# A change to a kernel

A Trainium2 kernel in raw Bass. Each change is traced through the code before it is run; then its result is given, and at the end why.

## The inputs

From the reference program:

~~~python
D_MODEL = 1024
BATCH = 1
SEQ = 256
DEPTH = 1
RET_HEADS = 4
RET_QK_DIM = 128
RET_V_DIM = 256
RET_CHUNK = 128
ROPE_BASE = 10000.0
MOBA_HEADS = 8
MOBA_HEAD_DIM = 128
MOBA_BLOCK = 256
MOBA_TOPK = 3
MOBA_Q_CHUNK = 16
D_FF = 2816
CONV_WIDTH = 3
NORM_EPS = 1e-6
RET_QK = RET_HEADS * RET_QK_DIM
RET_V = RET_HEADS * RET_V_DIM
MOBA_W = MOBA_HEADS * MOBA_HEAD_DIM
IN_SPLITS = (RET_QK, RET_QK, RET_V, RET_V, MOBA_W, MOBA_W, MOBA_W)
D_IN = RET_QK * 2 + RET_V * 2 + MOBA_W * 3
kernel_name = "hybrid_retention_moba_convffn"
_drawn_inputs = setup_inputs
def setup_inputs(seed: int = 0) -> dict:
    key = jax.random.key(seed)
    ks = jax.random.split(key, 18)
    f32 = jnp.float32
    def nrm(k, shape, fan_in):
        return jax.random.normal(k, shape, f32) * (fan_in ** -0.5)
    def gain(k, shape):
        return 1.0 + 0.02 * jax.random.normal(k, shape, f32)
    def small(k, shape):
        return 0.02 * jax.random.normal(k, shape, f32)
    L = DEPTH
    return {
        "x": jax.random.normal(ks[0], (BATCH, SEQ, D_MODEL), f32),
        "attn_norm": gain(ks[1], (L, D_MODEL)),
        "w_in": nrm(ks[2], (L, D_MODEL, D_IN), D_MODEL),
        "ret_norm_gain": gain(ks[3], (L, RET_V)),
        "ret_norm_bias": small(ks[4], (L, RET_V)),
        "moba_q_gain": gain(ks[5], (L, MOBA_HEAD_DIM)),
        "moba_k_gain": gain(ks[6], (L, MOBA_HEAD_DIM)),
        "w_ret_o": nrm(ks[7], (L, RET_V, D_MODEL), RET_V),
        "w_moba_o": nrm(ks[8], (L, MOBA_W, D_MODEL), MOBA_W),
        "w_gate": nrm(ks[9], (L, D_MODEL, 2 * D_MODEL), D_MODEL),
        "b_gate": small(ks[10], (L, 2 * D_MODEL)),
        "w_out": nrm(ks[11], (L, D_MODEL, D_MODEL), D_MODEL),
        "ffn_norm": gain(ks[12], (L, D_MODEL)),
        "w_up": nrm(ks[13], (L, D_MODEL, 2 * D_FF), D_MODEL),
        "conv_w": nrm(ks[14], (L, CONV_WIDTH, 2 * D_FF), CONV_WIDTH),
        "conv_b": small(ks[15], (L, 2 * D_FF)),
        "w_down": nrm(ks[16], (L, D_FF, D_MODEL), D_FF),
    }
def setup_inputs(seed=0):
    import zlib
    import numpy as np
    out = dict(_drawn_inputs(seed))
    spreads = {}
    factors = {'attn_norm': 3.532,
     'ret_norm_gain': 8.0,
     'ret_norm_bias': 8.0,
     'moba_q_gain': 8.0,
     'moba_k_gain': 8.0,
     'b_gate': 8.0,
     'ffn_norm': 12.365,
     'conv_b': 12.013}
    for name, (base, spread) in spreads.items():
        noise = np.random.default_rng([zlib.crc32(name.encode()), seed]).standard_normal(out[name].shape)
        drawn = base * np.exp(spread * noise) if base else spread * noise
        out[name] = __import__('jax').numpy.asarray(drawn.astype(out[name].dtype))
    for name, factor in factors.items():
        out[name] = (out[name] * factor).astype(out[name].dtype)
    return out
~~~

## The kernel

This version passes the check below. Parts that the changes do not touch are left out, as marked.

~~~python
import math
import numpy as np
import concourse.bass as bass
from concourse import mybir
from contextlib import ExitStack
P = 128
SEQ, D = 256, 1024
NT = SEQ // P
KT = D // P
RET_HEADS, RET_QK, RET_V = 4, 128, 256
MOBA_HEADS, HEAD = 8, 128
D_FF = 2816
EPS = 1e-6
BLOCK_COLS = 512
HALF_ELEMS = 2048
SLOTS = 4
UP_COLS = 256
UP_BLOCKS = D_FF // UP_COLS
DOWN_HALVES = D_FF // P // 2
WARM_UP = 17, 6
QK_SCALE = 1.0 / math.sqrt(HEAD)
MASKED = -3.0e38
(V_R0, V_R1, Q_R, K_R, G_R0, G_R1, Q_M0, Q_M1, K_M0, K_M1, V_M0, V_M1,
 GATE_R0, GATE_R1, RET_O0, RET_O1, GATE_M0, GATE_M1, MOBA_O0, MOBA_O1,
 OUT0, OUT1, UP0) = range(23)
DOWN_FIRST_HALF = 2 * (UP0 + UP_BLOCKS)
HALVES = DOWN_FIRST_HALF + DOWN_HALVES
UNITS = {}
for _name, _count in (("h", 4), ("ret_scores", 4), ("ret_out", 4), ("q_m0", 2), ("ret_t0", 2),
                      ("q_m1", 2), ("ret_t1", 2), ("k_m0", 2), ("k_m1", 2), ("scores0", 4), ("scores1", 4),
                      ("probs0", 4), ("moba_out0", 2), ("probs1", 4), ("moba_out1", 2), ("h2", 4)):
    UNITS[_name] = (sum(c for _, c in UNITS.values()), _count)
def unit(name, j):
    return UNITS[name][0] + j
COL_Q_GAIN, COL_K_GAIN, COL_RET_GAIN, COL_RET_BIAS, COL_GATE_BIAS, COL_CONV = 0, 1, 2, 10, 18, 34
CONV_COLS = 16 * UP_BLOCKS
COLS = COL_CONV + CONV_COLS
def hybrid_layer(nc, x, weights, gain_rows, cols, ident_in, mask_in, rotary_in, decay_in, out):
    f32 = mybir.dt.float32
    f32r = mybir.dt.float32r
    ALU = mybir.AluOpType
    ACT = mybir.ActivationFunctionType
    x_view = x.rearrange("(t p) d -> p t d", p=P)
    out_view = out.rearrange("(t p) d -> p t d", p=P)
    with ExitStack() as ctx:
        def sb(name, shape, dt=f32):
            return ctx.enter_context(nc.sbuf_tensor(name, shape, dt))
        def sem(name):
            return ctx.enter_context(nc.semaphore(name))
        raw = [sb(f"w_raw{r}", [P, HALF_ELEMS]) for r in range(SLOTS)]
        w_hi = [sb(f"w_hi{r}", [P, HALF_ELEMS], f32r) for r in range(SLOTS)]
        w_lo = [sb(f"w_lo{r}", [P, HALF_ELEMS], f32r) for r in range(SLOTS)]
        h_hi = sb("h_hi", [P, KT, SEQ], f32r)
        h_lo = sb("h_lo", [P, KT, SEQ], f32r)
        a_hi = sb("a_hi", [P, D_FF // P, SEQ], f32r)
        a_lo = sb("a_lo", [P, D_FF // P, SEQ], f32r)
        area = sb("area", [P, 8192])
        xs = sb("xs", [P, 2048])
        ys = sb("ys", [P, 2048])
        ident = sb("ident", [P, P])
        mask = sb("mask", [P, 2 * P])
        col = sb("col", [P, COLS])
        ss_x = sb("ss_x", [P, 2])
        inv_x = sb("inv_x", [P, 2])
# ... lines 65 to 84 left out
        v_r = area[:, 4096:6144].rearrange("p (t d) -> p t d", t=NT)
# ... lines 86 to 90 left out
        gain_row = area[:, 5120:6144]
        PAD = 2
        u_in = area[:, 0:2 * 4 * (PAD + SEQ)].rearrange("p (b m s) -> p b m s", b=2, m=4)
        conv = area[:, 2064:2064 + 2048].rearrange("p (b m s) -> p b m s", b=2, m=4)
        discard = a_hi[:, 2 * KT:2 * KT + 4, :].rearrange("p k (i c) -> p (k i) c", c=P)
        prod = area[:, 6144:7168].rearrange("p (b m s) -> p b m s", b=2, m=2)
        x_tok = xs[:, :].rearrange("p (t d) -> p t d", t=NT)
        y_tok = ys[:, :].rearrange("p (t d) -> p t d", t=NT)
        qn = xs[:, :].rearrange("p (b t d) -> p b t d", b=2, t=NT)
        ret_probs = xs[:, 0:1536].rearrange("p (h s) -> p h s", h=4)
        probs = [xs[:, 0:1536].rearrange("p (h s) -> p h s", h=4),
                 ys[:, 0:1536].rearrange("p (h s) -> p h s", h=4)]
        merged = ys[:, :].rearrange("p (k s) -> p k s", k=KT)
        bank = [ctx.enter_context(nc.psum_tensor(f"bank{i}", [P, 512], f32)) for i in range(8)]
        raw_loaded = [sem(f"raw_loaded{r}") for r in range(SLOTS)]
        raw_start = sem("raw_start")
        hi_ready = sem("hi_ready")
        lo_ready = sem("lo_ready")
        piece_hi = sem("piece_hi")
        piece_lo = sem("piece_lo")
        half_used = sem("half_used")
        bank_read = [sem(f"bank_read{s}") for s in range(2)]
        unit_made = sem("unit_made")
        unit_read = [sem(f"unit_read{k}") for k in range(4)]
        x_loaded = [sem(f"x_loaded{t}") for t in range(NT)]
        gain_loaded = sem("gain_loaded")
        ident_loaded = sem("ident_loaded")
        rotary_loaded = sem("rotary_loaded")
        tables_loaded = sem("tables_loaded")
        x_again = sem("x_again")
        gain2_loaded = sem("gain2_loaded")
        zeros_ready = sem("zeros_ready")
        sums_x = [sem(f"sums_x{t}") for t in range(NT)]
        inv_x_ready = sem("inv_x_ready")
        xn_ready = sem("xn_ready")
        h_hi_ready = sem("h_hi_ready")
        rot_ready = sem("rot_ready")
        gn_stats_ready = sem("gn_stats_ready")
        gn_rstd_ready = sem("gn_rstd_ready")
        sums_qk = sem("sums_qk")
# ... lines 131 to 156 left out
        pool_step = sem("pool_step")
        def ubank(u):
            return bank[4 + u % 4]
        def wait_unit_read(eng, u):
            eng.wait_ge(unit_read[u % 4], u // 4 + 1)
        def wait_bank_read(eng, b, j):
            eng.wait_ge(bank_read[b % 2], 2 * (b // 2) + j + 1)
        def block_bank(b, j):
            return bank[2 * (b % 2) + j]
        block = ctx.enter_context(nc.Block())
        @block.sync
        def _(sp):
            for t in range(NT):
                sp.dma_start(x_tok[:, t, :], x_view[:, t, :]).then_inc(x_loaded[t], 16)
            for c in range(2):
                part = slice(c * HALF_ELEMS // 2, (c + 1) * HALF_ELEMS // 2)
                sp.dma_start(raw[0][:, part], weights[0, :, part]).then_inc(raw_loaded[0] if c else raw_start, 16)
            for r in range(1, SLOTS):
                sp.dma_start(raw[r][:, :], weights[r]).then_inc(raw_loaded[r], 16)
            ROUNDS = (HALVES - SLOTS) // SLOTS
            with sp.Fori(0, ROUNDS) as i:
                for r in range(SLOTS):
                    sp.wait_ge(lo_ready, i * SLOTS + (r + 1))
                    sp.dma_start(raw[r][:, :], weights[i * SLOTS + (r + SLOTS)]).then_inc(raw_loaded[r], 16)
            for n in range(SLOTS * (ROUNDS + 1), HALVES):
                sp.wait_ge(lo_ready, n - SLOTS + 1)
                sp.dma_start(raw[n % SLOTS][:, :], weights[n]).then_inc(raw_loaded[n % SLOTS], 16)
            for t in range(NT):
                for n in range(2):
                    sp.wait_ge(out_ready, 2 * t + n + 1)
                    sp.dma_start(out_view[:, t, 512 * n:512 * n + 512],
                                 y_tok[:, t, 512 * n:512 * n + 512]).then_inc(stored, 16)
            sp.wait_ge(stored, 16 * 4)
        @block.gpsimd
        def _(pool):
            done = [0]
            def step(ins):
                done[0] += 1
                ins.then_inc(pool_step, 1)
                pool.wait_ge(pool_step, done[0])
            def inv_sqrt(dst, src, factor, width):
                step(nc.gpsimd.tensor_scalar(dst, src, factor, EPS, ALU.mult, ALU.add))
                return nc.gpsimd.tensor_tensor(dst, dst, neg_half[:, 0:width], ALU.pow)
            step(nc.gpsimd.memset(neg_half[:, :], -0.5))
            for t in range(NT):
                pool.wait_ge(sums_x[t], 1)
                inv_sqrt(inv_x[:, t:t + 1], ss_x[:, t:t + 1], 1.0 / D, 1).then_inc(inv_x_ready, 1)
            pool.wait_ge(gn_stats_ready, 1)
            inv_sqrt(gn_rstd[:, :], gn_mv[:, :, 1], 1.0, 8).then_inc(gn_rstd_ready, 1)
            for q in range(4):
                pool.wait_ge(sums_qk, 2 * (q + 1))
                inv_sqrt(inv_qk[:, q, :], ss_qk[:, q, :], 1.0 / HEAD, 8).then_inc(inv_qk_ready, 1)
            pool.wait_ge(unit_made, unit("probs0", 3) + 1)
            pool.dma_start(x_tok, x_view).then_inc(x_again, 16)
            pool.dma_start(gain_row, gain_rows[1:2, :].partition_broadcast(P)).then_inc(gain2_loaded, 16)
            pool.wait_ge(sums_x2, 2)
            step(nc.gpsimd.tensor_scalar(inv_x2[:, :], ss_x2[:, 0:NT], 1.0 / D, EPS, ALU.mult, ALU.add))
            for t in range(NT):
                pool.wait_ge(sums_x2, 3 + t)
                step(nc.gpsimd.tensor_scalar(inv_x2[:, t:t + 1], ss_x2[:, NT + t:NT + t + 1], 1.0 / D,
                                             inv_x2[:, t:t + 1], ALU.mult, ALU.add))
                nc.gpsimd.tensor_tensor(inv_x2[:, t:t + 1], inv_x2[:, t:t + 1], neg_half[:, 0:1], ALU.pow)\
                    .then_inc(inv_x2_ready, 1)
        @block.tensor
        def _(pe):
            mm = nc.tensor.matmul
            def wait_bank_free(b):
                if b >= 2:
                    wait_bank_read(pe, b - 2, 1)
            def start_unit(name, j):
                u = unit(name, j)
                if u >= 4:
                    wait_unit_read(pe, u - 4)
                return ubank(u)
            def token_half(out_banks, n, tiles, first, last, order=None, chunk0=None, before=None):
                hi = w_hi[n % SLOTS][:, :].rearrange("p (k c) -> p k c", k=4)
                lo = w_lo[n % SLOTS][:, :].rearrange("p (k c) -> p k c", k=4)
                pairs = order or [(kk, t) for kk in range(4) for t in range(NT)]
                for kk, t in pairs:
                    if before and t == 0:
                        before(kk)
                    k = tiles[kk]
                    s_hi = h_hi[:, k, P * t:P * t + P]
                    s_lo = h_lo[:, k, P * t:P * t + P]
                    o = out_banks[t][:, :]
                    mm(o, s_hi, hi[:, kk, :], start=(first and kk == 0), stop=False)
                    mm(o, s_hi, lo[:, kk, :], start=False, stop=False)
                    ins = mm(o, s_lo, hi[:, kk, :], start=False, stop=(last and kk == 3))
                    if chunk0 is not None and (kk, t) == (3, 0):
                        ins.then_inc(chunk0, 1)
                return ins
            def token_block(b):
                for h in range(2):
                    n = 2 * b + h
                    def quarter_split(kk):
                        if h == 0 and kk == 2:
                            h_transposes(1)
                        if kk < 3:
                            pe.wait_ge(piece_lo, 3 * n + kk + 1)
                        else:
                            pe.wait_ge(lo_ready, n + 1)
                    if b == 0:
                        for t in range(NT):
                            wait_unit_read(pe, unit("h", 2 * h + t))
                    else:
                        pe.wait_ge(lo_ready, n + 1)
                    if h == 0:
                        wait_bank_free(b)
                    token_half([block_bank(b, t) for t in range(NT)], n, range(4 * h, 4 * h + 4), h == 0, h == 1,
                               before=quarter_split if b == 0 else None).then_inc(half_used, 1)
            def channel_half(banks, slot, r_hi, r_lo, h):
                hi = w_hi[slot][:, :].rearrange("p (k c) -> p k c", k=4)
                lo = w_lo[slot][:, :].rearrange("p (k c) -> p k c", k=4)
                for m in range(4):
                    o = banks[m // 2][:, SEQ * (m % 2):SEQ * (m % 2) + SEQ]
                    for kk in range(4):
                        k = 4 * h + kk
                        s_hi, s_lo = hi[:, kk, P * m:P * m + P], lo[:, kk, P * m:P * m + P]
                        mm(o, s_hi, r_hi[:, k, :], start=(k == 0 and m % 2 == 0), stop=False)
                        mm(o, s_hi, r_lo[:, k, :], start=False, stop=False)
                        ins = mm(o, s_lo, r_hi[:, k, :], start=False, stop=(k == KT - 1 and m % 2 == 1))
                return ins
            def channel_block(b, r_hi, r_lo):
                for h in range(2):
                    n = 2 * b + h
                    pe.wait_ge(lo_ready, n + 1)
                    if h == 0:
                        wait_bank_free(b)
                    channel_half([block_bank(b, 0), block_bank(b, 1)], n % SLOTS, r_hi, r_lo, h)\
                        .then_inc(half_used, 1)
            def transposes(name, j, pieces):
                o = start_unit(name, j)
                for c, piece in enumerate(pieces):
                    ins = nc.tensor.transpose(o[:, P * c:P * c + P], piece, ident[:, :])
                ins.then_inc(unit_made, 1)
            def head_transposes(name, b, src):
                for t in range(NT):
                    wait_bank_read(pe, b, t)
                    transposes(name, t, [src[:, t, P * h:P * h + P] for h in range(4)])
            pe.wait_ge(zeros_ready, 1)
            def keep_warm(count):
                for _ in range(count):
                    mm(bank[7][:, :], w_lo[SLOTS - 1][:, 0:P], w_lo[SLOTS - 1][:, 0:512], start=True, stop=True)
            keep_warm(WARM_UP[0])
            pe.wait_ge(ident_loaded, 16)
            def h_transposes(kh):
                for t in range(NT):
                    pe.wait_ge(xn_ready, 2 * kh + t + 1)
                    transposes("h", 2 * kh + t, [y_tok[:, t, P * k:P * k + P] for k in range(4 * kh, 4 * kh + 4)])
            def tail_ret_scores():
                for h in range(RET_HEADS):
                    if h == 0:
                        pe.wait_ge(rot_ready, 4)
                    o = start_unit("ret_scores", h)
                    mm(o[:, 0:SEQ], kr_t[:, h, 0:P], qr_t[:, h, :], start=True, stop=False)
                    mm(o[:, SEQ:SEQ + P], kr_t[:, h, P:SEQ], qr_t[:, h, P:SEQ], start=False, stop=True)\
                        .then_inc(unit_made, 1)
            def tail_ret_out():
                wait_bank_read(pe, V_R0, 1)
                wait_bank_read(pe, V_R1, 1)
                for h in range(RET_HEADS):
                    wait_unit_read(pe, unit("ret_scores", h))
                    o = start_unit("ret_out", h)
                    v0, v1 = (v_r[:, t, RET_V * h:RET_V * h + RET_V] for t in range(NT))
# ... lines 321 to 344 left out
            def tail_moba_out(g):
# ... lines 346 to 348 left out
                for j in range(2):
                    o = start_unit(f"moba_out{g}", j)
                    for i in range(2):
                        h = 4 * g + 2 * j + i
                        wait_unit_read(pe, unit(f"probs{g}", 2 * j + i))
                        v0, v1 = (v_m[:, t, HEAD * h:HEAD * h + HEAD] for t in range(NT))
                        mm(o[:, SEQ * i:SEQ * i + SEQ], v0, probs_t[:, h, 0:SEQ], start=(i == 0), stop=False)
                        ins = mm(o[:, SEQ * i + P:SEQ * i + SEQ], v1, probs_t[:, h, SEQ:SEQ + P],
                                 start=False, stop=(i == 1))
                    ins.then_inc(unit_made, 1)
            h_transposes(0)
            keep_warm(WARM_UP[1])
            token_block(V_R0)
            token_block(V_R1)
            channel_block(Q_R, h_hi, h_lo)
            channel_block(K_R, h_hi, h_lo)
            channel_block(G_R0, h_hi, h_lo)
# ... lines 366 to 423 left out
            for j in range(DOWN_HALVES):
# ... lines 425 to 445 left out
                if not last:
                    ins.then_inc(half_used, 1)
        @block.scalar
        def _(act):
            A = nc.scalar.activation
            nc.scalar.preload_act_table(ACT.Square)
            act.dma_start(ident[:, :], ident_in).then_inc(ident_loaded, 16)
            act.dma_start(gain_row, gain_rows[0:1, :].partition_broadcast(P)).then_inc(gain_loaded, 16)
            def split(n, r=None, count=None):
                r = n % SLOTS if r is None else r
                act.wait_ge(raw_loaded[r], 16 * (n // SLOTS + 1) if count is None else count)
                if not isinstance(n, int) or n >= SLOTS:
                    act.wait_ge(half_used, n - (SLOTS - 1))
                A(w_hi[r][:, :], raw[r][:, :], ACT.Copy).then_inc(hi_ready, 1)
            def split_quarter(n, q):
                if n == 0 and q == 0:
                    act.wait_ge(raw_start, 16)
                elif q == (2 if n == 0 else 0):
                    act.wait_ge(raw_loaded[n], 16)
                c = slice(512 * q, 512 * q + 512)
                A(w_hi[n][:, c], raw[n][:, c], ACT.Copy).then_inc(piece_hi, 1)
            def h_read(j):
                kh, t = divmod(j, 2)
                act.wait_ge(unit_made, unit("h", j) + 1)
                A(h_hi[:, 4 * kh:4 * kh + 4, P * t:P * t + P],
                  ubank(unit("h", j))[:, :].rearrange("p (k s) -> p k s", k=4), ACT.Copy).then_inc(h_hi_ready, 1)
            act.wait_ge(x_loaded[0], 16)
            A(y_tok[:, 0, :], x_tok[:, 0, :], ACT.Square, accum_out=ss_x[:, 0:1]).then_inc(sums_x[0], 1)
            act.dma_start(rotary, rotary_in).then_inc(rotary_loaded, 16)
            split_quarter(0, 0)
            h_read(0)
            h_read(1)
            split_quarter(0, 1)
            split_quarter(0, 2)
            h_read(2)
            split_quarter(0, 3)
            h_read(3)
            for q in range(4):
                split_quarter(1, q)
            act.dma_start(decay, decay_in).then_inc(tables_loaded, 16)
            act.dma_start(mask[:, :], mask_in).then_inc(tables_loaded, 16)
            act.dma_start(col[:, :], cols).then_inc(tables_loaded, 16)
            for n in range(2, SLOTS):
                split(n)
            act.wait_ge(tables_loaded, 48)
            def copy_block(b, dst):
                for t in range(NT):
                    act.wait_ge(half_used, 2 * b + 2)
                    A(dst(t), block_bank(b, t)[:, :], ACT.Copy).then_inc(bank_read[b % 2], 1)
            def head_read(name, dst, gain):
                for t in range(NT):
                    u = unit(name, t)
                    act.wait_ge(unit_made, u + 1)
                    A(dst[:, :, P * t:P * t + P], ubank(u)[:, :].rearrange("p (h s) -> p h s", h=4),
                      ACT.Identity, scale=col[:, gain:gain + 1]).then_inc(unit_read[u % 4], 1)
            def silu_gates(b):
                act.wait_ge(half_used, 2 * b + 2)
                for j in range(2):
                    k = 4 * (b - G_R0) + 2 * j
                    A(g_t[:, k:k + 2, :], block_bank(b, j)[:, :].rearrange("p (m s) -> p m s", m=2), ACT.Silu)\
                        .then_inc(bank_read[b % 2], 1)
            def square_heads(b):
                act.wait_ge(half_used, 2 * b + 2)
                if b > Q_M0:
                    act.wait_ge(sums_qk, 2 * (b - Q_M0))
                for t in range(NT):
                    for h in range(4):
                        ins = A(discard[:, 4 * t + h, :], block_bank(b, t)[:, HEAD * h:HEAD * h + HEAD], ACT.Square,
                                accum_out=ss_qk[:, b - Q_M0, 4 * t + h:4 * t + h + 1])
                    ins.then_inc(sums_qk, 1)
# ... lines 516 to 526 left out
            def ret_read(g):
                for j in range(2):
                    u = unit(f"ret_t{g}", j)
                    act.wait_ge(unit_made, u + 1)
                    for i in range(2):
                        k = 4 * g + 2 * j + i
                        ins = A(ret_t[:, k, :], ubank(u)[:, SEQ * i:SEQ * i + SEQ], ACT.Identity,
                                scale=col[:, COL_RET_GAIN + k:COL_RET_GAIN + k + 1],
                                bias=col[:, COL_RET_BIAS + k:COL_RET_BIAS + k + 1])
                    ins.then_inc(unit_read[u % 4], 1)
                for j in range(2 * g, 2 * g + 2):
                    act.wait_ge(ret_gated, j + 1)
                    A(a_hi[:, 2 * j:2 * j + 2, :], ret_t[:, 2 * j:2 * j + 2, :], ACT.Copy).then_inc(ret_hi_ready, 1)
            def exps(g):
                act.wait_ge(neg_max_ready, g + 1)
                for j in range(4):
                    for c, (lo_c, hi_c) in enumerate(((0, P), (P, P + SEQ))):
                        i = 8 * g + 2 * j + c
                        ins = A(probs[g][:, j, lo_c:hi_c], probs[g][:, j, lo_c:hi_c], ACT.Exp, scale=QK_SCALE,
                                bias=neg_max[:, i:i + 1], accum_out=row_sum[:, i:i + 1])
                ins.then_inc(exp_done, 1)
# ... lines 548 to 564 left out
            def square_x2(b):
                for t in range(NT):
                    c = 512 * (b - OUT0)
                    wait_bank_read(act, b, t)
                    A(y_tok[:, t, c:c + 512], x_tok[:, t, c:c + 512], ACT.Square,
                      accum_out=ss_x2[:, 2 * (b - OUT0) + t:2 * (b - OUT0) + t + 1]).then_inc(sums_x2, 1)
            def h2_high():
                for j in (0, 2, 1, 3):
                    t, kh = divmod(j, 2)
                    u = unit("h2", j)
                    act.wait_ge(unit_made, u + 1)
                    A(h_hi[:, 4 * kh:4 * kh + 4, P * t:P * t + P],
                      ubank(u)[:, :].rearrange("p (k s) -> p k s", k=4), ACT.Copy).then_inc(h2_hi_ready[kh], 1)
            first = {
                V_R0: lambda: copy_block(V_R0, lambda t: v_r[:, t, 0:512]),
                V_R1: lambda: copy_block(V_R1, lambda t: v_r[:, t, 512:1024]),
                G_R0: lambda: silu_gates(G_R0), G_R1: lambda: silu_gates(G_R1),
                Q_M0: lambda: square_heads(Q_M0),
                Q_M1: lambda: (head_read("q_m0", qm_t[:, 0:4], COL_Q_GAIN), square_heads(Q_M1)),
# ... lines 584 to 594 left out
                OUT0: lambda: square_x2(OUT0), OUT1: lambda: (square_x2(OUT1), h2_high()),
            }
            second = {
                Q_M1: lambda: ret_read(0), K_M0: lambda: ret_read(1),
                V_M1: lambda: exps(0),
                GATE_R0: lambda: sigmoid_gates(GATE_R0, GATE_R0, 0),
                GATE_R1: lambda: probs_read(0),
# ... lines 602 to 624 left out
            def up_high(jj, k, ready):
                act.wait_ge(prod_ready, ready)
                A(a_hi[:, k, :], prod[:, jj, :, :], ACT.Copy).then_inc(a_hi_ready, 1)
# ... lines 628 to 644 left out
        def _(dve):
# ... lines 646 to 649 left out
            def step(ins):
                done[0] += 1
                ins.then_inc(dve_step, 1)
                dve.wait_ge(dve_step, done[0])
            def split(n, r=None):
                r = n % SLOTS if r is None else r
                dve.wait_ge(hi_ready, n - 1)
                tt(w_lo[r][:, :], raw[r][:, :], w_hi[r][:, :].bitcast(f32), ALU.subtract).then_inc(lo_ready, 1)
            def split_quarter(n, q):
                dve.wait_ge(piece_hi, 4 * n + q + 1)
                c = slice(512 * q, 512 * q + 512)
                tt(w_lo[n][:, c], raw[n][:, c], w_hi[n][:, c].bitcast(f32), ALU.subtract)\
                    .then_inc(piece_lo if q < 3 else lo_ready, 1)
            def normalise(c, t):
                if c == 0:
                    dve.wait_ge(inv_x_ready, t + 1)
                stt(out=y_tok[:, t, 512 * c:512 * c + 512], in0=x_tok[:, t, 512 * c:512 * c + 512],
                    scalar=inv_x[:, t:t + 1], in1=gain_row[:, 512 * c:512 * c + 512],
                    op0=ALU.mult, op1=ALU.mult).then_inc(xn_ready, 1)
            def h_rest(j):
                kh, t = divmod(j, 2)
                u = unit("h", j)
                dve.wait_ge(h_hi_ready, j + 1)
                part = (slice(None), slice(4 * kh, 4 * kh + 4), slice(P * t, P * t + P))
                tt(h_lo[part], ubank(u)[:, :].rearrange("p (k s) -> p k s", k=4), h_hi[part].bitcast(f32),
                   ALU.subtract).then_inc(unit_read[u % 4], 1)
            nc.vector.memset(w_lo[SLOTS - 1][:, 0:512].bitcast(f32), 0.0).then_inc(zeros_ready, 1)
            dve.wait_ge(x_loaded[1], 16)
            nc.vector.tensor_tensor_reduce(out=y_tok[:, 1, :], in0=x_tok[:, 1, :], in1=x_tok[:, 1, :], scale=1.0,
                                           scalar=0.0, op0=ALU.mult, op1=ALU.add,
                                           accum_out=ss_x[:, 1:2]).then_inc(sums_x[1], 1)
            dve.wait_ge(gain_loaded, 16)
            for job, *args in ((normalise, 0, 0), (normalise, 0, 1), (split_quarter, 0, 0),
                               (h_rest, 0), (h_rest, 1), (normalise, 1, 0), (split_quarter, 0, 1), (normalise, 1, 1),
                               (split_quarter, 0, 2), (h_rest, 2), (split_quarter, 0, 3), (h_rest, 3),
                               (split_quarter, 1, 0), (split_quarter, 1, 1), (split_quarter, 1, 2),
                               (split_quarter, 1, 3)):
                job(*args)
            for n in range(2, SLOTS):
                split(n)
            dve.wait_ge(rotary_loaded, 16)
            dve.wait_ge(tables_loaded, 48)
            def rotate(b):
                dve.wait_ge(half_used, 2 * b + 2)
                half = RET_QK // 2
                tmp = xs[:, 0:512].rearrange("p (h s) -> p h s", h=2)
                def spread(table, a, z):
                    return table[a:z, :].unsqueeze(1).broadcast_to([z - a, 2, SEQ])
# ... lines 698 to 732 left out
            def qk_norm(b):
                q = b - Q_M0
                dve.wait_ge(inv_qk_ready, q + 1)
                if q >= 2:
                    dve.wait_ge(unit_made, unit(f"q_m{q - 2}", 1) + 1)
                for t in range(NT):
                    tt(qn[:, q % 2, t].rearrange("p (h d) -> p h d", h=4),
                       block_bank(b, t)[:, :].rearrange("p (h d) -> p h d", h=4),
                       inv_qk[:, q, 4 * t:4 * t + 4].unsqueeze(2).broadcast_to([P, 4, HEAD]), ALU.mult)\
                        .then_inc(bank_read[b % 2], 1)
            def ret_gate(g):
                for j in range(2 * g, 2 * g + 2):
                    wait_unit_read(dve, unit(f"ret_t{g}", j % 2))
                    k = slice(2 * j, 2 * j + 2)
                    tt(ret_t[:, k, :], ret_t[:, k, :], g_t[:, k, :], ALU.mult).then_inc(ret_gated, 1)
            def ret_low(g):
                for j in range(2 * g, 2 * g + 2):
                    k = slice(2 * j, 2 * j + 2)
                    dve.wait_ge(ret_hi_ready, j + 1)
                    tt(a_lo[:, k, :], ret_t[:, k, :], a_hi[:, k, :].bitcast(f32), ALU.subtract).then_inc(ret_split, 1)
# ... lines 753 to 811 left out
            def residual(b):
                for t in range(NT):
                    if b == OUT0:
                        dve.wait_ge(half_used, 2 * OUT0 + 3)
                        dve.wait_ge(x_again, 16)
                    elif t == 0:
                        dve.wait_ge(out_chunk0, 1)
                    else:
                        dve.wait_ge(half_used, 2 * OUT0 + 4)
                    c = 512 * (b - OUT0)
                    tt(x_tok[:, t, c:c + 512], block_bank(b, t)[:, :], x_tok[:, t, c:c + 512], ALU.add)\
                        .then_inc(bank_read[b % 2], 1)
            def norm2():
# ... lines 825 to 838 left out
                for jj in range(2):
                    nc.vector.memset(u_in[:, jj, :, 0:PAD], 0.0).then_inc(prod_ready, 1)
                dve.wait_ge(prod_ready, 2)
            first = {
# ... lines 843 to 847 left out
                OUT0: lambda: residual(OUT0), OUT1: lambda: (residual(OUT1), norm2()),
            }
            second = {
                G_R1: group_norm,
                Q_M0: lambda: qk_norm(Q_M0), Q_M1: lambda: (qk_norm(Q_M1), ret_gate(0), ret_low(0)),
                K_M0: lambda: (qk_norm(K_M0), ret_gate(1), ret_low(1)),
                K_M1: lambda: qk_norm(K_M1),
# ... lines 855 to 908 left out
def _block_halves(w, columns):
    m = w[:, columns].reshape(2, 4, P, BLOCK_COLS).transpose(0, 2, 1, 3)
    return [m[0].reshape(P, HALF_ELEMS), m[1].reshape(P, HALF_ELEMS)]
def _columns(v):
    return v.reshape(-1, P).T
# ... lines 914 to 943 left out
    return rotary, decay, mask, np.eye(P, dtype=np.float32)
def kernel(x, attn_norm, w_in, ret_norm_gain, ret_norm_bias, moba_q_gain, moba_k_gain, w_ret_o, w_moba_o,
# ... lines 946 to 951 left out
    rotary, decay, mask, eye = _tables()
    arrays = {
        "x": a["x"][0],
        "weights": _pack_weights(*(a[n][0] for n in ("w_in", "w_gate", "w_ret_o", "w_moba_o", "w_out", "w_up",
                                                     "w_down"))),
        "gain_rows": np.stack([a["attn_norm"][0], a["ffn_norm"][0]]),
        "cols": np.concatenate([_columns(a["moba_q_gain"][0]), _columns(a["moba_k_gain"][0]),
                                _columns(a["ret_norm_gain"][0]), _columns(a["ret_norm_bias"][0]),
                                _columns(a["b_gate"][0]), conv_cols], 1),
# ... lines 961 to 964 left out
    args = [nc.dram_tensor(k, v.shape, mybir.dt.from_np(v.dtype), kind="ExternalInput").ap()
            for k, v in arrays.items()]
    out = nc.dram_tensor("out_dram", (SEQ, D), mybir.dt.float32, kind="ExternalOutput").ap()
# ... lines 968 to 971 left out
~~~

## The check

Each version is built for the chip and then run in the instruction-level simulator with its race detector on. The run must end, and the outputs must be finite and agree with the reference within bounds. A version can fail by a data race, a semaphore race, a deadlock, NaN or inf, wrong values, a read of memory that it has not written, or a refusal by the build. The simulator fills memory that was never written with NaN and refuses most reads of bytes that still belong to an earlier tile. The race detector takes semaphore waits and drains, with what follows from them, as order. Queue order serves between TensorE's matmuls and transposes, except in the row-tile case below; on another engine it does not order a compute instruction's write after an earlier compute instruction's read, whatever the distance. It also counts as data races, when nothing orders them, two engines on one PSUM bank and 32-partition quadrant, reads included; two matmuls from different row tiles of one tiling mode into one bank and quadrant; and two Pool instructions in which different Q7 cores both read or both write the same 16 partitions, the cores being counted from each operand's start partition. A wait on an engine's compute instruction covers its earlier compute instructions. Most reads of SBUF or PSUM bytes last written under another tensor's name are refused, padding included.

## Change 1, to the kernel above

~~~diff
--- before.py
+++ after.py
@@ -17,7 +17,7 @@
 UP_COLS = 256
 UP_BLOCKS = D_FF // UP_COLS
 DOWN_HALVES = D_FF // P // 2
-WARM_UP = 17, 6
+WARM_UP = 8
 QK_SCALE = 1.0 / math.sqrt(HEAD)
 MASKED = -3.0e38
 (V_R0, V_R1, Q_R, K_R, G_R0, G_R1, Q_M0, Q_M1, K_M0, K_M1, V_M0, V_M1,
@@ -26,7 +26,7 @@
 DOWN_FIRST_HALF = 2 * (UP0 + UP_BLOCKS)
 HALVES = DOWN_FIRST_HALF + DOWN_HALVES
 UNITS = {}
-for _name, _count in (("h", 4), ("ret_scores", 4), ("ret_out", 4), ("q_m0", 2), ("ret_t0", 2),
+for _name, _count in (("inv_row", 1), ("ret_scores", 4), ("ret_out", 4), ("q_m0", 2), ("ret_t0", 2),
                       ("q_m1", 2), ("ret_t1", 2), ("k_m0", 2), ("k_m1", 2), ("scores0", 4), ("scores1", 4),
                       ("probs0", 4), ("moba_out0", 2), ("probs1", 4), ("moba_out1", 2), ("h2", 4)):
     UNITS[_name] = (sum(c for _, c in UNITS.values()), _count)
@@ -35,7 +35,7 @@
 COL_Q_GAIN, COL_K_GAIN, COL_RET_GAIN, COL_RET_BIAS, COL_GATE_BIAS, COL_CONV = 0, 1, 2, 10, 18, 34
 CONV_COLS = 16 * UP_BLOCKS
 COLS = COL_CONV + CONV_COLS
-def hybrid_layer(nc, x, weights, gain_rows, cols, ident_in, mask_in, rotary_in, decay_in, out):
+def hybrid_layer(nc, x, x_chan, weights, gain_row_in, gain_cols, cols, ident_in, mask_in, rotary_in, decay_in, out):
     f32 = mybir.dt.float32
     f32r = mybir.dt.float32r
     ALU = mybir.AluOpType
@@ -50,6 +50,7 @@
         raw = [sb(f"w_raw{r}", [P, HALF_ELEMS]) for r in range(SLOTS)]
         w_hi = [sb(f"w_hi{r}", [P, HALF_ELEMS], f32r) for r in range(SLOTS)]
         w_lo = [sb(f"w_lo{r}", [P, HALF_ELEMS], f32r) for r in range(SLOTS)]
+        gain_col = sb("gain_col", [P, KT])
         h_hi = sb("h_hi", [P, KT, SEQ], f32r)
         h_lo = sb("h_lo", [P, KT, SEQ], f32r)
         a_hi = sb("a_hi", [P, D_FF // P, SEQ], f32r)
@@ -92,9 +93,14 @@
         PAD = 2
         u_in = area[:, 0:2 * 4 * (PAD + SEQ)].rearrange("p (b m s) -> p b m s", b=2, m=4)
         conv = area[:, 2064:2064 + 2048].rearrange("p (b m s) -> p b m s", b=2, m=4)
+        xg_hi, xg_lo = a_hi[:, 0:KT, :], a_lo[:, 0:KT, :]
+        square_out = a_hi[:, 2 * KT:2 * KT + 4, :].rearrange("p k s -> p (k s)")
+        square_out2 = a_lo[:, 2 * KT:2 * KT + 4, :].rearrange("p k s -> p (k s)")
         discard = a_hi[:, 2 * KT:2 * KT + 4, :].rearrange("p k (i c) -> p (k i) c", c=P)
         prod = area[:, 6144:7168].rearrange("p (b m s) -> p b m s", b=2, m=2)
         x_tok = xs[:, :].rearrange("p (t d) -> p t d", t=NT)
+        x_t = xs[:, :].rearrange("p (k s) -> p k s", k=KT)
+        hn_t = area[:, 2048:4096].rearrange("p (k s) -> p k s", k=KT)
         y_tok = ys[:, :].rearrange("p (t d) -> p t d", t=NT)
         qn = xs[:, :].rearrange("p (b t d) -> p b t d", b=2, t=NT)
         ret_probs = xs[:, 0:1536].rearrange("p (h s) -> p h s", h=4)
@@ -104,6 +110,12 @@
         bank = [ctx.enter_context(nc.psum_tensor(f"bank{i}", [P, 512], f32)) for i in range(8)]
         raw_loaded = [sem(f"raw_loaded{r}") for r in range(SLOTS)]
         raw_start = sem("raw_start")
+        x_chan_loaded = [sem(f"x_chan_loaded{c}") for c in range(3)]
+        gain_col_loaded = sem("gain_col_loaded")
+        xg_hi_ready = sem("xg_hi_ready")
+        xg_lo_ready = sem("xg_lo_ready")
+        hn_ready = sem("hn_ready")
+        warm_done = sem("warm_done")
         hi_ready = sem("hi_ready")
         lo_ready = sem("lo_ready")
         piece_hi = sem("piece_hi")
@@ -113,7 +125,6 @@
         unit_made = sem("unit_made")
         unit_read = [sem(f"unit_read{k}") for k in range(4)]
         x_loaded = [sem(f"x_loaded{t}") for t in range(NT)]
-        gain_loaded = sem("gain_loaded")
         ident_loaded = sem("ident_loaded")
         rotary_loaded = sem("rotary_loaded")
         tables_loaded = sem("tables_loaded")
@@ -122,8 +133,8 @@
         zeros_ready = sem("zeros_ready")
         sums_x = [sem(f"sums_x{t}") for t in range(NT)]
         inv_x_ready = sem("inv_x_ready")
-        xn_ready = sem("xn_ready")
         h_hi_ready = sem("h_hi_ready")
+        h_ready = sem("h_ready")
         rot_ready = sem("rot_ready")
         gn_stats_ready = sem("gn_stats_ready")
         gn_rstd_ready = sem("gn_rstd_ready")
@@ -166,13 +177,18 @@
         block = ctx.enter_context(nc.Block())
         @block.sync
         def _(sp):
-            for t in range(NT):
-                sp.dma_start(x_tok[:, t, :], x_view[:, t, :]).then_inc(x_loaded[t], 16)
+            def load_x_chan(c, k0, k1):
+                sp.dma_start(xs[:, SEQ * k0:SEQ * k1], x_chan[:, SEQ * k0:SEQ * k1]).then_inc(x_chan_loaded[c], 16)
             for c in range(2):
+                load_x_chan(c, 2 * c, 2 * c + 2)
                 part = slice(c * HALF_ELEMS // 2, (c + 1) * HALF_ELEMS // 2)
                 sp.dma_start(raw[0][:, part], weights[0, :, part]).then_inc(raw_loaded[0] if c else raw_start, 16)
+            load_x_chan(2, 4, KT)
             for r in range(1, SLOTS):
                 sp.dma_start(raw[r][:, :], weights[r]).then_inc(raw_loaded[r], 16)
+                if r == 2:
+                    for t in range(NT):
+                        sp.dma_start(y_tok[:, t, :], x_view[:, t, :]).then_inc(x_loaded[t], 16)
             ROUNDS = (HALVES - SLOTS) // SLOTS
             with sp.Fori(0, ROUNDS) as i:
                 for r in range(SLOTS):
@@ -208,7 +224,7 @@
                 inv_sqrt(inv_qk[:, q, :], ss_qk[:, q, :], 1.0 / HEAD, 8).then_inc(inv_qk_ready, 1)
             pool.wait_ge(unit_made, unit("probs0", 3) + 1)
             pool.dma_start(x_tok, x_view).then_inc(x_again, 16)
-            pool.dma_start(gain_row, gain_rows[1:2, :].partition_broadcast(P)).then_inc(gain2_loaded, 16)
+            pool.dma_start(gain_row, gain_row_in.partition_broadcast(P)).then_inc(gain2_loaded, 16)
             pool.wait_ge(sums_x2, 2)
             step(nc.gpsimd.tensor_scalar(inv_x2[:, :], ss_x2[:, 0:NT], 1.0 / D, EPS, ALU.mult, ALU.add))
             for t in range(NT):
@@ -228,7 +244,7 @@
                 if u >= 4:
                     wait_unit_read(pe, u - 4)
                 return ubank(u)
-            def token_half(out_banks, n, tiles, first, last, order=None, chunk0=None, before=None):
+            def token_half(out_banks, n, tiles, first, last, order=None, chunk0=None, before=None, src=(h_hi, h_lo)):
                 hi = w_hi[n % SLOTS][:, :].rearrange("p (k c) -> p k c", k=4)
                 lo = w_lo[n % SLOTS][:, :].rearrange("p (k c) -> p k c", k=4)
                 pairs = order or [(kk, t) for kk in range(4) for t in range(NT)]
@@ -236,8 +252,7 @@
                     if before and t == 0:
                         before(kk)
                     k = tiles[kk]
-                    s_hi = h_hi[:, k, P * t:P * t + P]
-                    s_lo = h_lo[:, k, P * t:P * t + P]
+                    s_hi, s_lo = (part[:, k, P * t:P * t + P] for part in src)
                     o = out_banks[t][:, :]
                     mm(o, s_hi, hi[:, kk, :], start=(first and kk == 0), stop=False)
                     mm(o, s_hi, lo[:, kk, :], start=False, stop=False)
@@ -245,25 +260,23 @@
                     if chunk0 is not None and (kk, t) == (3, 0):
                         ins.then_inc(chunk0, 1)
                 return ins
-            def token_block(b):
+            def token_block(b, src=(h_hi, h_lo)):
                 for h in range(2):
                     n = 2 * b + h
                     def quarter_split(kk):
-                        if h == 0 and kk == 2:
-                            h_transposes(1)
+                        pe.wait_ge(xg_lo_ready, 4 * h + kk + 1)
                         if kk < 3:
                             pe.wait_ge(piece_lo, 3 * n + kk + 1)
                         else:
                             pe.wait_ge(lo_ready, n + 1)
-                    if b == 0:
-                        for t in range(NT):
-                            wait_unit_read(pe, unit("h", 2 * h + t))
-                    else:
+                    if b > 0:
                         pe.wait_ge(lo_ready, n + 1)
                     if h == 0:
                         wait_bank_free(b)
                     token_half([block_bank(b, t) for t in range(NT)], n, range(4 * h, 4 * h + 4), h == 0, h == 1,
-                               before=quarter_split if b == 0 else None).then_inc(half_used, 1)
+                               before=quarter_split if b == 0 else None, src=src).then_inc(half_used, 1)
+                    if b == V_R1 and h == 0:
+                        inv_rows()
             def channel_half(banks, slot, r_hi, r_lo, h):
                 hi = w_hi[slot][:, :].rearrange("p (k c) -> p k c", k=4)
                 lo = w_lo[slot][:, :].rearrange("p (k c) -> p k c", k=4)
@@ -280,6 +293,8 @@
                 for h in range(2):
                     n = 2 * b + h
                     pe.wait_ge(lo_ready, n + 1)
+                    if b == Q_R:
+                        pe.wait_ge(h_ready, h + 1)
                     if h == 0:
                         wait_bank_free(b)
                     channel_half([block_bank(b, 0), block_bank(b, 1)], n % SLOTS, r_hi, r_lo, h)\
@@ -296,13 +311,17 @@
             pe.wait_ge(zeros_ready, 1)
             def keep_warm(count):
                 for _ in range(count):
-                    mm(bank[7][:, :], w_lo[SLOTS - 1][:, 0:P], w_lo[SLOTS - 1][:, 0:512], start=True, stop=True)
-            keep_warm(WARM_UP[0])
-            pe.wait_ge(ident_loaded, 16)
-            def h_transposes(kh):
+                    ins = mm(bank[7][:, :], w_lo[SLOTS - 1][:, 0:P], w_lo[SLOTS - 1][:, 0:512], start=True, stop=True)
+                return ins
+            keep_warm(WARM_UP).then_inc(warm_done, 1)
+            def inv_rows():
+                pe.wait_ge(ident_loaded, 16)
+                pe.wait_ge(inv_x_ready, NT)
+                o = start_unit("inv_row", 0)
                 for t in range(NT):
-                    pe.wait_ge(xn_ready, 2 * kh + t + 1)
-                    transposes("h", 2 * kh + t, [y_tok[:, t, P * k:P * k + P] for k in range(4 * kh, 4 * kh + 4)])
+                    ins = mm(o[:, P * t:P * t + P], inv_x[:, t:t + 1].broadcast_to([P, P]), ident[:, :],
+                             start=(t == 0), stop=(t == NT - 1))
+                ins.then_inc(unit_made, 1)
             def tail_ret_scores():
                 for h in range(RET_HEADS):
                     if h == 0:
@@ -356,10 +375,8 @@
                         ins = mm(o[:, SEQ * i + P:SEQ * i + SEQ], v1, probs_t[:, h, SEQ:SEQ + P],
                                  start=False, stop=(i == 1))
                     ins.then_inc(unit_made, 1)
-            h_transposes(0)
-            keep_warm(WARM_UP[1])
-            token_block(V_R0)
-            token_block(V_R1)
+            token_block(V_R0, (xg_hi, xg_lo))
+            token_block(V_R1, (xg_hi, xg_lo))
             channel_block(Q_R, h_hi, h_lo)
             channel_block(K_R, h_hi, h_lo)
             channel_block(G_R0, h_hi, h_lo)
@@ -449,8 +466,8 @@
         def _(act):
             A = nc.scalar.activation
             nc.scalar.preload_act_table(ACT.Square)
+            act.dma_start(gain_col[:, :], gain_cols).then_inc(gain_col_loaded, 16)
             act.dma_start(ident[:, :], ident_in).then_inc(ident_loaded, 16)
-            act.dma_start(gain_row, gain_rows[0:1, :].partition_broadcast(P)).then_inc(gain_loaded, 16)
             def split(n, r=None, count=None):
                 r = n % SLOTS if r is None else r
                 act.wait_ge(raw_loaded[r], 16 * (n // SLOTS + 1) if count is None else count)
@@ -464,34 +481,42 @@
                     act.wait_ge(raw_loaded[n], 16)
                 c = slice(512 * q, 512 * q + 512)
                 A(w_hi[n][:, c], raw[n][:, c], ACT.Copy).then_inc(piece_hi, 1)
-            def h_read(j):
-                kh, t = divmod(j, 2)
-                act.wait_ge(unit_made, unit("h", j) + 1)
-                A(h_hi[:, 4 * kh:4 * kh + 4, P * t:P * t + P],
-                  ubank(unit("h", j))[:, :].rearrange("p (k s) -> p k s", k=4), ACT.Copy).then_inc(h_hi_ready, 1)
-            act.wait_ge(x_loaded[0], 16)
-            A(y_tok[:, 0, :], x_tok[:, 0, :], ACT.Square, accum_out=ss_x[:, 0:1]).then_inc(sums_x[0], 1)
+            def xg_high(k):
+                A(xg_hi[:, k, :], x_t[:, k, :], ACT.Identity, scale=gain_col[:, k:k + 1]).then_inc(xg_hi_ready, 1)
+            act.wait_ge(gain_col_loaded, 16)
+            for k in range(KT):
+                if k in (0, 2, 4):
+                    act.wait_ge(x_chan_loaded[k // 2], 16)
+                xg_high(k)
+                split_quarter(k // 4, k % 4)
             act.dma_start(rotary, rotary_in).then_inc(rotary_loaded, 16)
-            split_quarter(0, 0)
-            h_read(0)
-            h_read(1)
-            split_quarter(0, 1)
-            split_quarter(0, 2)
-            h_read(2)
-            split_quarter(0, 3)
-            h_read(3)
-            for q in range(4):
-                split_quarter(1, q)
             act.dma_start(decay, decay_in).then_inc(tables_loaded, 16)
             act.dma_start(mask[:, :], mask_in).then_inc(tables_loaded, 16)
             act.dma_start(col[:, :], cols).then_inc(tables_loaded, 16)
-            for n in range(2, SLOTS):
-                split(n)
+            split(2)
+            act.wait_ge(x_loaded[0], 16)
+            A(square_out, y_tok[:, 0, :], ACT.Square, accum_out=ss_x[:, 0:1]).then_inc(sums_x[0], 1)
+            split(3)
             act.wait_ge(tables_loaded, 48)
+            for t in range(NT):
+                act.wait_ge(inv_x_ready, t + 1)
             def copy_block(b, dst):
                 for t in range(NT):
                     act.wait_ge(half_used, 2 * b + 2)
                     A(dst(t), block_bank(b, t)[:, :], ACT.Copy).then_inc(bank_read[b % 2], 1)
+            def scale_block(b, dst):
+                for t in range(NT):
+                    act.wait_ge(half_used, 2 * b + 2)
+                    A(dst(t), block_bank(b, t)[:, :], ACT.Identity, scale=inv_x[:, t:t + 1])\
+                        .then_inc(bank_read[b % 2], 1)
+            def h_high():
+                for kh in range(2):
+                    k = slice(4 * kh, 4 * kh + 4)
+                    if kh == 0:
+                        act.wait_ge(hn_ready, 1)
+                    else:
+                        wait_unit_read(act, unit("inv_row", 0))
+                    A(h_hi[:, k, :], hn_t[:, k, :], ACT.Copy).then_inc(h_hi_ready, 1)
             def head_read(name, dst, gain):
                 for t in range(NT):
                     u = unit(name, t)
@@ -576,8 +601,8 @@
                     A(h_hi[:, 4 * kh:4 * kh + 4, P * t:P * t + P],
                       ubank(u)[:, :].rearrange("p (k s) -> p k s", k=4), ACT.Copy).then_inc(h2_hi_ready[kh], 1)
             first = {
-                V_R0: lambda: copy_block(V_R0, lambda t: v_r[:, t, 0:512]),
-                V_R1: lambda: copy_block(V_R1, lambda t: v_r[:, t, 512:1024]),
+                V_R0: lambda: scale_block(V_R0, lambda t: v_r[:, t, 0:512]),
+                V_R1: lambda: scale_block(V_R1, lambda t: v_r[:, t, 512:1024]),
                 G_R0: lambda: silu_gates(G_R0), G_R1: lambda: silu_gates(G_R1),
                 Q_M0: lambda: square_heads(Q_M0),
                 Q_M1: lambda: (head_read("q_m0", qm_t[:, 0:4], COL_Q_GAIN), square_heads(Q_M1)),
@@ -595,6 +620,7 @@
                 OUT0: lambda: square_x2(OUT0), OUT1: lambda: (square_x2(OUT1), h2_high()),
             }
             second = {
+                V_R0: h_high,
                 Q_M1: lambda: ret_read(0), K_M0: lambda: ret_read(1),
                 V_M1: lambda: exps(0),
                 GATE_R0: lambda: sigmoid_gates(GATE_R0, GATE_R0, 0),
@@ -660,33 +686,37 @@
                 c = slice(512 * q, 512 * q + 512)
                 tt(w_lo[n][:, c], raw[n][:, c], w_hi[n][:, c].bitcast(f32), ALU.subtract)\
                     .then_inc(piece_lo if q < 3 else lo_ready, 1)
-            def normalise(c, t):
-                if c == 0:
-                    dve.wait_ge(inv_x_ready, t + 1)
-                stt(out=y_tok[:, t, 512 * c:512 * c + 512], in0=x_tok[:, t, 512 * c:512 * c + 512],
-                    scalar=inv_x[:, t:t + 1], in1=gain_row[:, 512 * c:512 * c + 512],
-                    op0=ALU.mult, op1=ALU.mult).then_inc(xn_ready, 1)
-            def h_rest(j):
-                kh, t = divmod(j, 2)
-                u = unit("h", j)
-                dve.wait_ge(h_hi_ready, j + 1)
-                part = (slice(None), slice(4 * kh, 4 * kh + 4), slice(P * t, P * t + P))
-                tt(h_lo[part], ubank(u)[:, :].rearrange("p (k s) -> p k s", k=4), h_hi[part].bitcast(f32),
-                   ALU.subtract).then_inc(unit_read[u % 4], 1)
+            def xg_low(k):
+                dve.wait_ge(xg_hi_ready, k + 1)
+                stt(out=xg_lo[:, k, :], in0=x_t[:, k, :], scalar=gain_col[:, k:k + 1], in1=xg_hi[:, k, :].bitcast(f32),
+                    op0=ALU.mult, op1=ALU.subtract).then_inc(xg_lo_ready, 1)
+            def normalise():
+                u = unit("inv_row", 0)
+                dve.wait_ge(unit_made, u + 1)
+                for k in range(KT):
+                    ins = stt(out=hn_t[:, k, :], in0=x_t[:, k, :], scalar=gain_col[:, k:k + 1], in1=ubank(u)[:, 0:SEQ],
+                              op0=ALU.mult, op1=ALU.mult)
+                    if k == 3:
+                        ins.then_inc(hn_ready, 1)
+                ins.then_inc(unit_read[u % 4], 1)
+                for kh in range(2):
+                    k = slice(4 * kh, 4 * kh + 4)
+                    dve.wait_ge(h_hi_ready, kh + 1)
+                    tt(h_lo[:, k, :], hn_t[:, k, :], h_hi[:, k, :].bitcast(f32), ALU.subtract).then_inc(h_ready, 1)
             nc.vector.memset(w_lo[SLOTS - 1][:, 0:512].bitcast(f32), 0.0).then_inc(zeros_ready, 1)
+            dve.wait_ge(gain_col_loaded, 16)
+            for k in range(KT):
+                if k in (0, 2, 4):
+                    dve.wait_ge(x_chan_loaded[k // 2], 16)
+                xg_low(k)
+                split_quarter(k // 4, k % 4)
+            split(2)
             dve.wait_ge(x_loaded[1], 16)
-            nc.vector.tensor_tensor_reduce(out=y_tok[:, 1, :], in0=x_tok[:, 1, :], in1=x_tok[:, 1, :], scale=1.0,
+            nc.vector.tensor_tensor_reduce(out=square_out2, in0=y_tok[:, 1, :], in1=y_tok[:, 1, :], scale=1.0,
                                            scalar=0.0, op0=ALU.mult, op1=ALU.add,
                                            accum_out=ss_x[:, 1:2]).then_inc(sums_x[1], 1)
-            dve.wait_ge(gain_loaded, 16)
-            for job, *args in ((normalise, 0, 0), (normalise, 0, 1), (split_quarter, 0, 0),
-                               (h_rest, 0), (h_rest, 1), (normalise, 1, 0), (split_quarter, 0, 1), (normalise, 1, 1),
-                               (split_quarter, 0, 2), (h_rest, 2), (split_quarter, 0, 3), (h_rest, 3),
-                               (split_quarter, 1, 0), (split_quarter, 1, 1), (split_quarter, 1, 2),
-                               (split_quarter, 1, 3)):
-                job(*args)
-            for n in range(2, SLOTS):
-                split(n)
+            dve.wait_ge(warm_done, 1)
+            split(3)
             dve.wait_ge(rotary_loaded, 16)
             dve.wait_ge(tables_loaded, 48)
             def rotate(b):
@@ -848,6 +878,7 @@
                 OUT0: lambda: residual(OUT0), OUT1: lambda: (residual(OUT1), norm2()),
             }
             second = {
+                V_R0: normalise,
                 G_R1: group_norm,
                 Q_M0: lambda: qk_norm(Q_M0), Q_M1: lambda: (qk_norm(Q_M1), ret_gate(0), ret_low(0)),
                 K_M0: lambda: (qk_norm(K_M0), ret_gate(1), ret_low(1)),
@@ -952,9 +983,11 @@
     rotary, decay, mask, eye = _tables()
     arrays = {
         "x": a["x"][0],
+        "x_chan": a["x"][0].T.reshape(KT, P, SEQ).transpose(1, 0, 2).reshape(P, KT * SEQ),
         "weights": _pack_weights(*(a[n][0] for n in ("w_in", "w_gate", "w_ret_o", "w_moba_o", "w_out", "w_up",
                                                      "w_down"))),
-        "gain_rows": np.stack([a["attn_norm"][0], a["ffn_norm"][0]]),
+        "gain_row": a["ffn_norm"],
+        "gain_cols": _columns(a["attn_norm"][0]),
         "cols": np.concatenate([_columns(a["moba_q_gain"][0]), _columns(a["moba_k_gain"][0]),
                                 _columns(a["ret_norm_gain"][0]), _columns(a["ret_norm_bias"][0]),
                                 _columns(a["b_gate"][0]), conv_cols], 1),
~~~

### Trace

1. The hunks in order.
 - `WARM_UP = 8`: one warm-up loop on bank 7.
 - UNITS: `("h", 4)` becomes `("inv_row", 1)`, so every later unit number falls by 3.
 - New inputs `x_chan`, `gain_row`, `gain_cols`; new tensor `gain_col` [128, 8] f32.
 - Views: `xg_hi`/`xg_lo` on a_hi/a_lo rows 0-7, `square_out`/`square_out2` on rows 16-19, `x_t` on xs, `hn_t` on area 2048:4096.
 - Semaphores: x_chan_loaded, gain_col_loaded, xg_*_ready, hn_ready, warm_done and h_ready added; gain_loaded and xn_ready removed.
 - SP: x_chan goes into xs, x into ys (`y_tok`).
 - PE: V_R0 and V_R1 multiply unnormalised xg; `inv_rows` in the middle of V_R1; Q_R waits on h_ready.
 - ACT: xg_high, scale_block, h_high. DVE: xg_low, normalise in `second[V_R0]`.

2. Mathematics. V = (x·gain·inv)W, with inv per token. xg is x·gain by channel, and `scale_block` multiplies by `inv_x[:, t:t+1]`, whose partition is the token of tile t. The product is right. `inv_rows`: out[m, n] = sum over p of inv[p, t]·ident[p, n] = inv[n, t] in every row m. `hn_t[p, k, s]` = x·gain·inv is then h in channel order. The fp32 matmul with identity is exact enough.

3. Unit renumbering. Banks are `4 + u % 4`; inv_row is u=0 (bank 4), ret_scores u=1..4, ret_out 5..8, q_m0 9,10, ret_t0 11,12, q_m1 13,14, ret_t1 15,16, k_m0 17,18, k_m1 19,20, scores0 21..24, scores1 25..28, probs0 29..32, moba_out0 33,34, probs1 35..38, moba_out1 39,40, h2 41..44. Unit reads use `unit_read[u % 4]` with count u//4+1. Each unit's read needs increment k in order on one semaphore. Is there a consumer that hard-codes a bank or unit number? The printed consumers use `unit(...)`. In the passing code, h2 started at 44, now 41.

4. Could two engines increment one unit_read semaphore out of order? In the old numbering ret_scores 4..7 and so on. A unit u's PE start waits for u-4's read, so its own read follows; each semaphore's increments are serial per residue. With u<4 no wait exists, and those are the first of each residue. Sound.

5. Bank 7 and the warm-up. Unit 3 (ret_scores 2) is bank 7, formerly h unit 3. PE wrote it in warm-up, and PE follows itself in queue order. Previously the second unit on bank 7 was after. `start=True` on ret_scores clears the bits. No reader of warm-up output exists.

6. `w_lo[3]` is zeroed by DVE, read by the warm-up, and then `split(3)` overwrites it after `dve.wait_ge(warm_done, 1)`. The warm_done increment sits on the last matmul, which covers earlier ones. In the old code the split's order followed through h chains; now explicit. Closed by that line.

7. split counts. `split(n)` on DVE waits `hi_ready >= n - 1`: split(2) 1, split(3) 2; ACT increments hi_ready by split(2), split(3). lo_ready: quarters q=3 for n=0,1 give 1,2, then 3,4. PE `lo_ready >= n+1`. Quarters: piece_lo in order 3n+kk+1, the same. `split_quarter(k // 4, k % 4)` for k=0..7 gives (0,0)..(1,3). Loads: ACT waits raw_start at (0,0), raw_loaded[0] 16 at (0,2), raw_loaded[1] 16 at (1,0). DVE reads raw after piece_hi, which comes after those waits. Fine.

8. xg chain. x_chan parts: c=0 channels 0-1, c=1 2-3, c=2 4-7; waits at k in (0,2,4), with `k // 2` giving 0,1,2. Each single-use semaphore reaches 16. `xg_low(k)` waits `xg_hi_ready >= k+1`, and reads gain_col after its own wait. The low part is x·gain − hi, computed in fp32. PE waits `xg_lo_ready >= 4*h+kk+1`, which implies xg_hi[k] complete through DVE's wait. `before(kk)` fires at t==0 only, and pairs run kk outer. For b=1 all eight are already awaited. Is ACT Identity written into f32r allowed? The h and w Copies wrote f32r likewise; head_read used Identity with scale.

9. ACT deadlock question. ACT's order: xg_high 0, quarter, ..., split(2), wait x_loaded[0], square, split(3), tables, `inv_x_ready` waits 1 and 2. Pool needs sums_x[0] (ACT, before) and sums_x[1] (DVE after split(2)). DVE split(2) needs hi_ready 1. No cycle. SP issues everything here without waiting until the Fori. `split` for n<4 has no half_used wait.

10. Overwrites of ys. x goes to y_tok by DMA; the squares now read y_tok and write square_out. Old code wrote y_tok. Who next writes ys? merged or probs[1] or group-norm work, much later; their writers follow chains below. square_out is a_hi rows 16-19, 4·256=1024 elements: shape [P, 1024] matches y_tok[:, 0, :]. square_out2 is in a_lo, f32r dtype output on tensor_tensor_reduce. `discard` has the same rows in a_hi, f32r, and is written by ACT too. ACT write after ACT write of square_out to discard: does order exist? `square_heads(Q_M0)` waits half_used 14, which follows PE V_R1's inv_rows wait on inv_x_ready, hence Pool's wait on sums_x[0]. Closed. a_lo rows 16-19 are next written in up_low, far later.

11. xs lifetime. `rotate` writes `tmp = xs[:, 0:512]` on DVE, after `half_used >= 2*Q_R+2 = 6`. xs readers: ACT xg_high (ordered through xg_hi_ready awaited by DVE), DVE xg_low and normalise's `x_t` reads. DVE write after DVE reads is not ordered by queue. Half 6 is channel Q_R, whose PE wait is `h_ready >= 2`, incremented by the last DVE subtract; "a wait on an engine's compute instruction covers its earlier compute instructions". So PE's increment carries all normalise reads, and DVE waits for it. Closed.

12. hn_t lifetime: area 2048:4096. v_r is 4096:6144, so no overlap. Some other owners of area 0:4096 are declared in omitted lines (rotary, decay, qr_t or similar). The rotary DMA is issued by ACT early, and `decay` too; whether either shares 2048:4096 is not printed. `gain_row` is area 5120:6144, which overlaps v_r: formerly the gain row lived there until V_R0's copy. Now gain_row is only loaded late, under `probs0` wait; fine, as before. rotary was at some place safe from v_r and gain_row; rotate's output and ret tensors probably occupy 0:2048 and 2048:4096 as qr_t and kr_t (4·256=1024 each). rotate(Q_R) writing anything over hn_t would follow half 6, after h_ready 2; ACT's h_high reads precede h_ready through h_hi_ready. g_t (8·256=2048) is written by ACT after half_used of G_R0, also after. Only DMA-loaded tables would matter; unseen, and no guess is made.

13. a_hi rows 0-7 under xg: next writes are ret_read's a_hi copies on ACT, waiting ret_gated; far after V_R1's half 4. a_lo rows by ret_low after ret_hi_ready. V_R1's PE reads complete before half_used 4, which ACT and DVE awaited earlier. Closed.

14. inv_rows. Position: after token_half h=0 of V_R1, with the second half's accumulation open in banks 2,3. inv_row goes to bank 4; no bank shared. Two matmuls: t=0 start=True clears the bank and writes columns 0:128; t=1 start=False to 128:256 finds clear bits and overwrites. The stationary operand is `broadcast_to([P, P])` with step 0 on f32 [128,1]; ident is f32 moving, 128 columns. fp32 both. Is a zero-step stationary access legal? Partition dimension steps one row; later dims are element steps; step 0 is encodable, and the fast-load range covers -1,023 to 1,024 steps and excludes FP32 anyway. Here inv_x is [P,2], so `inv_x[:, t:t+1]` is a [P,1] slice, and broadcasting a size-one dim works as in the passing code's `broadcast_to` after unsqueeze. Waits: ident 16, inv_x_ready 2 — the latter covers both pow instructions.

15. inv_x_ready deadlock? PE waits for Pool, which needs ACT's and DVE's sums; those need nothing from V_R1. But ACT's tail waits inv_x_ready in the prologue and the V_R0 scale after. Closed.

16. normalise runs in DVE `second[V_R0]`; it needs unit_made 1, from PE in V_R1 half 0. PE V_R1 half 0 is n=2: lo_ready 3, and wait_bank_free(1) does nothing as b<2. After inv_rows, half n=3 needs lo_ready 4, done in the prologue. The main loop's layout is left out, and presumably splits halves 2b+4, 2b+5 around `first` and `second`. For b=0: splits n=4 and 5 need ACT `half_used >= n-3` = 1, 2, which are V_R0. Should `second` sit between them, PE still reaches unit_made 1 without either. ACT's h_high waits hn_ready 1 then unit_read[0] 1, both by DVE. DVE waits h_hi_ready 1 and 2 by ACT. ACT h_high's position relative to its splits: DVE split(4) waits hi_ready 3; ACT does split(4) before or after h_high? If both put jobs in the same order, no cross wait. Were DVE's `split` before second and ACT's after second, ACT would need DVE's hn_ready while DVE needs ACT's hi_ready. The printed dictionaries give the same slot name on both sides; earlier `second` pairs such as ret_read/ret_gate in Q_M1 have the same two-way dependence (unit_read to ret_gated to ret_hi_ready), so that slot order is compatible.

17. hn_t read by DVE and `unit_read[0]`. The tt subtract reads hn_t written by the same DVE. Same-engine read after write needs a wait: `dve.wait_ge(h_hi_ready, kh+1)`; ACT h_high kh=0 waited hn_ready (on k=3, covering 0-3), kh=1 waited unit_read[0]≥1 (on k=7). So covered. PSUM bank 4: DVE reads after unit_made; the next writer is ret_scores u=4 (h=3), which waits unit_read[0]≥1. Closed. The inv_row unit in bank 4 is read only by DVE.

18. The stt in normalise has x_t in SBUF and one tensor in PSUM, with scalar in SBUF at partition 0; legal. xg_low has two SBUF inputs both at partition 0.

19. Banks 0-3: `scale_block` increments bank_read[b % 2] twice as copy_block did. ACT reads inv_x after its explicit waits 1 and 2; two waits are satisfied by 2 increments from one Pool engine.

20. h_hi_ready, removed waits: `x_again` DMA into xs by Pool after probs0, as before. Its order against xs reads follows from unit_made of probs0 (value 33), after everything on PE. unit_made is incremented only by PE in order. ident's consumers elsewhere rely on PE's wait in inv_rows, which precedes later transposes. ret_scores' tail runs after Q_R. Closed.

21. half_used increments: token_block still one each. The h_lo/h_hi write by DVE/ACT versus V_R: V_R uses xg, so h is free. G_R and later read h after Q_R's wait. h2 later overwrites as before.

22. x_loaded DMA to ys after raw[2]; nobody wrote ys earlier. Later ys writers on DVE/ACT: DVE's read of y_tok[1] is followed by Pool's wait on sums_x[1], ACT's and PE's waits on inv_x_ready, so order carries. If group_norm or rotate writes ys, it comes after half 6. Closed.

23. Space: gain_col adds 32 bytes per partition. Named tensors: 12 at 8 KiB = 98304; h 16384; a 45056; area 32768; xs, ys 16384; ident 512, mask 1024, col (34+176)·4 = 840; total 211272 bytes, about 206.3 KiB, plus 32, against roughly 208 KiB (212992). Remaining about 1,500 bytes minus omitted small statistics tensors (ss_x, inv_x, ss_qk, neg_half, gn_mv and the like). By the widths that the printed uses suggest, for some of them: ss_x and inv_x 16, ss_qk and inv_qk 32 floats each 256, neg_half 32, gn_mv 64, gn_rstd 32, neg_max and row_sum 16 each 128, x2 sums 24. That is under 700 for these, so several hundred bytes likely remain unless something unseen is large. The 32 fits, even with each tensor padded to 32 bytes.

24. Host: `x.T.reshape(8,128,256).transpose(1,0,2)` puts channel 128k+p at [p, k·256+s]; matching x_t. Contiguity of this array is made by unseen lines of kernel or by numpy input. `gain_row_in` is `a["ffn_norm"]` of shape (1, 1024), like `gain_rows[1:2, :]`. The dictionary order x, x_chan, weights, gain_row, gain_cols, cols matches the signature. `_columns` gives [128, 8].

25. Weighing. No fault is found. The riskiest accesses are hn_t in area 2048:4096 against unseen tables, and the zero-step stationary in `inv_rows`. The first is closed for later engine writers by `pe.wait_ge(h_ready, h + 1)` and half_used 6; the tables' location is unprinted. The forecast is a pass, with the remaining doubt on a data race over area.

Verdict before the run: it passes the check (chance of passing: 77 in 100).

### Result

The version passed the check. It also gave the right result on a Trainium2 chip.

## Why change 1 passed

A near version failed with a data race:

~~~text
RaceCondition: Single-core race (core 0)
WRITE(w_lo3) without proper synchronization with prior op READ(w_lo3) which is PE instruction #8, but this WRITE is only synchronized with PE instructions through #0.
Prior Instruction I-176 :  PE Matmult out=[dt.float32@bank7_set:[[512, 128], [1, 512]]] in=[dt.float32r@w_lo3_set:[[2048, 128], [1, 512]], dt.float32r@w_lo3_set:[[2048, 128], [1, 128]]] start_tensor_calc=True stop_tensor_calc=True tile_size=(128, 128) tile_position=(0, 0) 
[cut]
~~~

From that version to this one:

~~~diff
--- before.py
+++ after.py
@@ -116,4 +116,5 @@
         xg_lo_ready = sem("xg_lo_ready")
         hn_ready = sem("hn_ready")
+        warm_done = sem("warm_done")
         hi_ready = sem("hi_ready")
         lo_ready = sem("lo_ready")
@@ -311,6 +312,7 @@
             def keep_warm(count):
                 for _ in range(count):
-                    mm(bank[7][:, :], w_lo[SLOTS - 1][:, 0:P], w_lo[SLOTS - 1][:, 0:512], start=True, stop=True)
-            keep_warm(WARM_UP)
+                    ins = mm(bank[7][:, :], w_lo[SLOTS - 1][:, 0:P], w_lo[SLOTS - 1][:, 0:512], start=True, stop=True)
+                return ins
+            keep_warm(WARM_UP).then_inc(warm_done, 1)
             def inv_rows():
                 pe.wait_ge(ident_loaded, 16)
@@ -714,4 +716,5 @@
                                            scalar=0.0, op0=ALU.mult, op1=ALU.add,
                                            accum_out=ss_x[:, 1:2]).then_inc(sums_x[1], 1)
+            dve.wait_ge(warm_done, 1)
             split(3)
             dve.wait_ge(rotary_loaded, 16)
~~~

The place most easily broken is `w_lo[SLOTS - 1]`. DVE zeroes its first 512 columns, the warm-up matmuls read them on PE, and DVE's `split(3)` then overwrites the whole slot. In the old code that order came through the h chain: DVE's `h_rest` waited `h_hi_ready`, ACT's `h_read` waited `unit_made`, and PE's transposes stood behind the warm-up: `h_transposes(0)` behind the first batch, `h_transposes(1)` in V_R0 behind both. The change removes that chain. Up to `split(3)`, the DVE waits printed now, apart from the one on `warm_done`, rest on loads, ACT's splits and xg work, none of which waits for PE.

`dve.wait_ge(warm_done, 1)` restores the order, because `keep_warm(WARM_UP).then_inc(warm_done, 1)` puts the increment on the last matmul and a wait on it covers the earlier ones; that rule comes from the check as stated.

The near version lacked the semaphore, the increment and the wait. Its message reports a WRITE(w_lo3) against the READ(w_lo3) of PE instruction #8, a Matmult into bank7 with both operands from w_lo3: a warm-up matmul. The write was ordered with PE only through #0. The writer is cut from the message; the wait whose addition passed stands directly before DVE's `split(3)`, the first write of `w_lo[3]` after the zeroing in the printed code.

The trace in hindsight. The forecast was right. Step 6 decided it: it names the zeroing, the warm-up read, the overwrite, the lost h chain and the line that closes it. Step 25 nevertheless ranks hn_t and the zero-step stationary as riskiest and leaves the warm-up slot out.

Step 3 says "h2 41..44"; moba_out1 at 39,40 gives h2 41 to 44, correct. Step 23's "211272 bytes" recounts as 98304+16384+45056+32768+16384+512+1024+840 = 211272, correct.

Steps 12, 16 and 24 rested on left-out lines: the tables' place in area, the slot order of the main loop, and array contiguity. Step 23 guessed widths. The pass settles those for the simulator; the chip run gave the right result too, including the zero-step stationary.

To carry over. When a change removes waits that ran through another engine's chain, check each buffer that chain also protected, here a weight slot borrowed for warm-up matmuls, and find the wait that now orders its next overwrite after the last read.
